# A change to a kernel

A Trainium2 kernel in raw Bass. Each change is traced through the code before it is run; then its result is given, and at the end why.

## The inputs

From the reference program:

~~~python
D_MODEL = 1024
BATCH = 1
SEQ = 512
DEPTH = 1
HEAD_DIM = 64
NSA_HEADS = 8
NSA_KV_GROUPS = 2
FOX_HEADS = 8
ROT_DIM = HEAD_DIM // 4
ROPE_THETA = 500000.0
CMP_BLOCK = 32
CMP_STRIDE = 16
SEL_BLOCK = 64
N_SEL = 8
WINDOW = 512
Q_BLOCK = 128
N_EXPERTS = 32
TOP_K = 4
D_FF = D_MODEL
SWIGLU_ALPHA = 1.702
SWIGLU_LIMIT = 7.0
MOE_BLOCK = 128
NORM_EPS = 1e-6
NEG = -1e30
FORCE_BONUS = 1e4
NSA_Q = NSA_HEADS * HEAD_DIM
NSA_KV = NSA_KV_GROUPS * HEAD_DIM
NSA_GATE = NSA_HEADS * 3
FOX_W = FOX_HEADS * HEAD_DIM
IN_SIZES = [NSA_Q, NSA_KV, NSA_KV, NSA_KV, NSA_KV, NSA_KV, NSA_KV, NSA_GATE, FOX_W, FOX_W, FOX_W, FOX_HEADS, D_MODEL, D_MODEL]
IN_COLS = sum(IN_SIZES)
IN_SPLITS = [int(v) for v in np.cumsum(IN_SIZES)[:-1]]
kernel_name = 'hybrid_nsa_fox_moe_block'
_drawn_inputs = setup_inputs
def setup_inputs(seed: int = 0) -> dict:
    key = jax.random.key(seed)
    ks = jax.random.split(key, 20)
    L, D, E, F = DEPTH, D_MODEL, N_EXPERTS, D_FF
    nrm = lambda k, shape: jax.random.normal(k, shape, jnp.float32)
    return {
        'x': nrm(ks[0], (BATCH, SEQ, D)),
        'positions': jax.random.randint(ks[1], (BATCH, 1), 0, 1024, jnp.int32) + jnp.arange(SEQ, dtype=jnp.int32)[None, :],
        'norm1_g': 1.0 + 0.02 * nrm(ks[2], (L, D)),
        'w_in': nrm(ks[3], (L, D, IN_COLS)) * D ** -0.5,
        'cmp_pos_emb': 0.1 * nrm(ks[4], (L, 2, CMP_BLOCK, HEAD_DIM)),
        'cmp_w1': nrm(ks[5], (L, 2, CMP_BLOCK * HEAD_DIM, HEAD_DIM)) * (CMP_BLOCK * HEAD_DIM) ** -0.5,
        'cmp_w2': nrm(ks[6], (L, 2, HEAD_DIM, HEAD_DIM)) * HEAD_DIM ** -0.5,
        'fox_f_bias': 2.0 + 0.5 * nrm(ks[7], (L, FOX_HEADS)),
        'w_proj_nsa': nrm(ks[8], (L, NSA_Q, D)) * NSA_Q ** -0.5,
        'w_proj_fox': nrm(ks[9], (L, FOX_W, D)) * FOX_W ** -0.5,
        'w_out': nrm(ks[10], (L, D, D)) * D ** -0.5,
        'norm2_g': 1.0 + 0.02 * nrm(ks[11], (L, D)),
        'router_w': nrm(ks[12], (L, D, E)) * D ** -0.5,
        'router_b': 0.01 * nrm(ks[13], (L, E)),
        'expert_w1': nrm(ks[14], (L, E, D, 2 * F)) * D ** -0.5,
        'expert_b1': 0.01 * nrm(ks[15], (L, E, 2 * F)),
        'expert_w2': nrm(ks[16], (L, E, F, D)) * F ** -0.5,
        'expert_b2': 0.01 * nrm(ks[17], (L, E, D)),
        'norm_f_g': 1.0 + 0.02 * nrm(ks[18], (D,)),
    }
def setup_inputs(seed=0):
    import zlib
    import numpy as np
    out = dict(_drawn_inputs(seed))
    spreads = {}
    factors = {'expert_b1': 8.0, 'expert_b2': 8.0, 'norm_f_g': 2.908}
    for name, (base, spread) in spreads.items():
        noise = np.random.default_rng([zlib.crc32(name.encode()), seed]).standard_normal(out[name].shape)
        drawn = base * np.exp(spread * noise) if base else spread * noise
        out[name] = __import__('jax').numpy.asarray(drawn.astype(out[name].dtype))
    for name, factor in factors.items():
        out[name] = (out[name] * factor).astype(out[name].dtype)
    return out
~~~

## The kernel

This version passes the check below. Parts that the changes do not touch are left out, as marked.

~~~python
from contextlib import ExitStack
import numpy as np
import concourse.bass as bass
from concourse import mybir
F32 = mybir.dt.float32
BF16 = mybir.dt.bfloat16
F16 = mybir.dt.float16
I32 = mybir.dt.int32
ALU = mybir.AluOpType
ACT = mybir.ActivationFunctionType
AX = mybir.AxisListType
P = 128
# ... lines 13 to 15 left out
NK = D // P
DH = 64
NH = 8
G = 2
HPG = NH // G
CB, CS = 32, 16
NC = (S - CB) // CS + 1
ROT = DH // 4
E = 32
TOPK = 4
F = D
TG = 32
# ... lines 28 to 34 left out
UP_B, DOWN_B = 512, 768
# ... lines 36 to 43 left out
N_VW = P + NH * 3 + NH
NCP = 32
P_OFF = {3: 0, 2: 512, 0: 896, 1: 1024}
P_LEN = 1280
PT_OFF = {0: 0, 1: 4, 3: 7, 2: 8}
# ... lines 49 to 57 left out
        self.eng, self.sem, self.n, self.turn = eng, sem, 0, 0
# ... lines 59 to 79 left out
        self.bank = dict(names)
        self.at = {}
# ... lines 82 to 102 left out
def hybrid_block(nc, x, positions, norm1_g, w_in, cmp_pos_emb, cmp_w1, cmp_w2, fox_f_bias, w_proj_nsa,
                 w_proj_fox, w_out, norm2_g, router_w, router_b, expert_w1, expert_b1, expert_w2,
                 expert_b2, norm_f_g, rope_freqs, out):
    with ExitStack() as ctx:
        def sb(name, shape, dt=F32):
            return ctx.enter_context(nc.sbuf_tensor(name, shape, dt))
        def sem(name):
            return ctx.enter_context(nc.semaphore(name))
# ... lines 111 to 170 left out
        ident = sb("ident", [P, P])
# ... lines 172 to 189 left out
        ps = ctx.enter_context(nc.psum_tensor("ps", [P, 8, 512], F32))
        o_bank = ps[:, O_BANK, :]
        def work(b):
            return ps[:, b, :]
        def scores(h, t):
            bank, at = {3: (3 * h, 0), 2: (3 * h + 1, 0), 0: (3 * h + 1, 384), 1: (SHARED, 2 * P * h)}[t]
            return ps[:, bank, at:at + P * (t + 1)]
        def turned_at(h, k):
            return ps[:, SHARED, 2 * P * h:2 * P * (h + 1)] if k == 2 else ps[:, 3 * h + k, :]
# ... lines 199 to 259 left out
        b_rows = pT_f[:, 0:UP_B + DOWN_B]
        b_cols = pT_f[:, UP_B + DOWN_B:2 * (UP_B + DOWN_B)]
        b_down = pT_f[:, 0:DOWN_B]
        b_last = [pT_f[:, DOWN_B:DOWN_B + 512], pcT[:, 0:256]]
# ... lines 264 to 293 left out
        gate_y = v_fox[:, 1, 0:2 * E].rearrange("p (n e) -> p n e", n=2)
# ... lines 295 to 307 left out
        yb = [v[:, 0:768] for v in halves(hT_f[:, 2048:4096])]
# ... lines 309 to 320 left out
        hc_g, hc_u = ([ps[:, at:at + NG, 256 * n:256 * n + 256] for at in (HC, HC_FIRST)] for n in range(2))
        Y_BANK, Y_LAST = 4, 6
        y_ps, y_last = (ps[:, at:at + 2, :].rearrange("p a b -> p (a b)")[:, 0:768] for at in (Y_BANK, Y_LAST))
        x2_half = x2_d.rearrange("a (h d) -> (a h) d", h=2)
        x2_quarter = x2_d.rearrange("a (h d) -> (a h) d", h=4)
        def turned_x2(u, c, end):
            return ps[:, 5 if u == 2 * NT - 1 and c >= 2 else u, c * P:end * P]
        def routed(t, n):
            return ps[:, 2 * t, n * E:(n + 1) * E]
        def table_of(e, end):
            return ps[0:CAP, 0 if end <= HOT_PARTS[0][1] else 1, 4 * e:4 * end].rearrange("p (e v) -> p e v", v=4)
        def late_of(e, end):
            return ps[0:CAP, 2, 3 * e:3 * end].rearrange("p (e v) -> p e v", v=3)
        b_up = mask[:, :]
        def bias_of(e, first, n):
            col = b_cols[:, first:first + n].rearrange("p (k e) -> p k e", e=E)
            return col[:, :, e:e + 1] if isinstance(e, int) else col[:, :, bass.ds(e, 1)]
        now_b = cmp_one[:, :, :, :].rearrange("p a b c -> p (a b c)")
        up_now, down_now = (now_b[:, 32 * n:32 * n + w // TG].unsqueeze(2) for n, w in enumerate((UP_B, DOWN_B)))
        def blocks(v):
            return v.rearrange("p (k m) -> p k m", m=TG)
        xs_f = xs[:, :, :].rearrange("p t d -> p (t d)")
        RESIDUAL = 6
        W1_FIRST, W1_SECOND, W1_LATER = (0, 1, 2, 3), (4, 5, 2, RESIDUAL), (4, 5, 2, 3)
        W2_SLOTS, W2_LAST = (0, 1), W1_LATER[0:2]
        def pair_slot(k):
            return xs_f if k == RESIDUAL else ring[:, 2 * k:2 * k + 2, :].rearrange("p c n -> p (c n)")
        def w1_slots(e):
            return {0: W1_FIRST, 1: W1_SECOND}.get(e, W1_LATER) if isinstance(e, int) else W1_LATER
        def slab(k, h):
            return pair_slot(k)[:, 2048 * h:2048 * h + 2048]
        def up_slab(k, h, j):
            return slab(k, h).rearrange("p (n j m) -> p n j m", n=2, j=4)[:, :, j, :]
        w_mix_loaded = [sem("w_mix_loaded%d" % b) for b in range(2)]
        w_o_loaded = sem("w_o_loaded")
        b_loaded = sem("b_loaded")
        router_loaded = sem("router_loaded")
        mix_full = sem("mix_full")
        mix_sig = sem("mix_sig")
        mix_free = sem("mix_free")
        mix_used = sem("mix_used")
# ... lines 362 to 379 left out
        up_taken, down_taken = sem("up_taken"), sem("down_taken")
        b_down_ready = sem("b_down_ready")
        y_summed = sem("y_summed")
        b_last_ready = sem("b_last_ready")
# ... lines 384 to 386 left out
        slabs_loaded = [sem("slabs_loaded%d" % b) for b in range(6)]
        w1_used = sem("w1_used")
        w2_used = sem("w2_used")
        now_ready = sem("now_ready")
        xg_loaded = [sem("xg_loaded%d" % b) for b in range(2)]
        xT_full = sem("xT_full")
        xg_taken = sem("xg_taken")
        count_taken = sem("count_taken")
        spread_full = sem("spread_full")
        xT_ready = sem("xT_ready")
# ... lines 397 to 403 stand in the diff
        y_ready = sem("y_ready")
        y_half_ready = sem("y_half_ready")
        y_stored = [sem("y_stored%d" % b) for b in range(2)]
        extra_ready = sem("extra_ready")
        ov_hot = sem("ov_hot")
        ov_now = sem("ov_now")
        ov_w = sem("ov_w")
# ... lines 411 to 426 left out
        def _(sp):
# ... lines 428 to 447 left out
            def load_gate(c, b):
                for n, at in enumerate((C_GN, C_GF)):
                    sp.dma_start(w_gate[b][n], w_in_v[:, :, bass.ds(at + P * c, P)]).then_inc(w_gate_loaded[b], 16)
# ... lines 451 to 470 left out
            def load_fox(j, part):
                at = (C_FQ, C_FK, C_FV)[part]
                sp.dma_start(w_fox[:, part, :, :], w_in_v[:, :, bass.ds(at + P * j, P)])\
# ... lines 474 to 483 left out
            def next_fox(fills, j):
                for part, name in enumerate(("fq", "fk", "fv")):
# ... lines 486 to 501 left out
            def load_mix(c, b):
                w, s = w_mix[b], w_mix_loaded[b]
                for a in range(G):
                    src = w_proj_nsa[0].rearrange("(a i d) n -> a d i n", a=G, d=DH)[a]
                    sp.dma_start(w["pn"][a * DH:(a + 1) * DH, :, :], src[:, :, bass.ds(P * c, P)]).then_inc(s, 16)
                src = w_proj_fox[0].rearrange("(k p) n -> p k n", p=P)
                sp.dma_start(w["pf"][:, :, :], src[:, :, bass.ds(P * c, P)]).then_inc(s, 16)
# ... lines 509 to 511 left out
            for q in range(4):
                rows = b_rows[TG * q:TG * q + TG, :]
                sp.dma_start(rows[:, 0:UP_B].rearrange("e (n m) -> e n m", n=2),
                             expert_b1[0].rearrange("e (n j m) -> j e n m", n=2, j=4)[q]).then_inc(b_loaded, 16)
                sp.dma_start(rows[:, UP_B:UP_B + 512], expert_b2[0][:, q % 2 * 512:q % 2 * 512 + 512]).then_inc(b_loaded, 16)
                sp.dma_start(rows[:, UP_B + 512:], expert_b2[0][:, 256 * q:256 * q + 256]).then_inc(b_loaded, 16)
# ... lines 518 to 528 left out
            def load_pair(e, u):
                if u < NK // 2:
                    src = expert_w1[0].rearrange("e (p u c) n -> e p u (c n)", p=P, c=2)
                else:
                    src = expert_w2[0].rearrange("e (p u c) n -> e p u (c n)", p=P, c=4)
                at = u % (NK // 2)
                slot = w1_slots(e)[u] if u < NK // 2 else W2_SLOTS[at]
                src = src[bass.ds(e, 1), :, at, :] if not isinstance(e, int) else src[e:e + 1, :, at, :]
                sp.dma_start(pair_slot(slot), src.rearrange("e p n -> (e p) n")).then_inc(slabs_loaded[u], 16)
# ... lines 538 to 555 left out
            for u in range(2):
                sp.wait_ge(slabs_loaded[u], 16)
# ... lines 558 to 563 left out
            sp.wait_ge(slabs_loaded[3], 16)
            load_pair(1, 3)
            for u in range(2):
                sp.wait_ge(w1_used, 2 * u + 2)
                load_pair(0, NK // 2 + u)
            sp.wait_ge(w1_used, 6)
            load_pair(1, 2)
            sp.wait_ge(w1_used, 8)
            sp.wait_ge(slabs_loaded[3], 32)
            load_pair(2, 3)
            for u in range(3):
                sp.wait_ge(w1_used, NK + 2 * u + 2)
                load_pair(2, u)
            def load_w1(e):
                for u in range(NK // 2):
                    sp.wait_ge(w1_used, NK * (e - 1) + 2 * u + 2)
                    load_pair(e, u)
            def load_w2(e):
                for u in range(2):
# ... lines 583 to 592 stand in the diff
                load_w2(e)
            load_last_w2()
            sp.wait_ge(x2_stored, 16 * (NT + 1))
            sp.dma_start(gf_b, norm_f_g.unsqueeze(0).partition_broadcast(P)).then_inc(pos_loaded, 16)
            sp.wait_ge(extra_ready, 1)
            total = sp.value_load(extra[0:1, NX:NX + 1], min_val=0, max_val=MAX_EXTRA)
            with sp.Fori(0, MAX_EXTRA) as o:
                with sp.If(total > o):
                    e = sp.value_load(extra[0:1, bass.ds(o, 1)], min_val=0, max_val=E - 1)
                    sp.wait_ge(w2_used, 4 * E - 2)
                    sp.wait_ge(ov_act, 2 * o + 2)
                    sp.sem_inc(sp_took, 1)
                    for c in range(NK):
                        src = expert_w1[0].rearrange("e (p c) n -> e p c n", p=P)[bass.ds(e, 1), :, c, :]
                        sp.dma_start(ring[:, c, :], src.rearrange("e p n -> (e p) n")).then_inc(ov_w, 16)
                    for c in range(4):
                        src = expert_w2[0].rearrange("e (p s k) n -> e p s (k n)", p=P, k=2)[bass.ds(e, 1), :, c, :]
                        sp.dma_start(ring[:, NK + c, :], src.rearrange("e p n -> (e p) n")).then_inc(ov_w, 16)
                    sp.wait_ge(ov_y, 32 * o + 32)
                    sp.sem_inc(sp_took, 1)
            for b in range(2):
                sp.wait_ge(y_stored[b], 32 * E // 2)
# ... lines 615 to 621 left out
        def _(pool):
# ... lines 623 to 626 left out
            step.link(pool.memset(ident[:, :], 0.0))
            pool.affine_select(out=ident[:, :], in_=ident[:, :], compare_op=ALU.not_equal, fill=1.0, base=0,
# ... lines 629 to 657 left out
            def rope_part(src):
                pool.tensor_tensor(ropeT, src, rope_cos[:, :], ALU.mult).then_inc(pool_rope, 1)
            pool.wait_ge(sines, 2)
            for n, src in enumerate((q_plain, q_rope)):
# ... lines 662 to 664 left out
                rope_part(src)
# ... lines 666 to 699 left out
            for q in range(4):
                step.link(pool.memset(half_of[TG * q:TG * q + TG, :], float(2 * (S + 1) + q % 2)))
                step.link(pool.memset(quarter_of[TG * q:TG * q + TG, :], float(4 * (S + 1) + q)))
                step.link(pool.memset(quarter_at[TG * q:TG * q + TG, :], float(4 * S + q)))
# ... lines 704 to 728 left out
            def now_gather(e, b):
                at = idx_q[:, e, :] if isinstance(e, int) else idx_q[:, bass.ds(e, 1), :].rearrange("p a g -> p (a g)")
                pool.tensor_copy(now_q[b], at).then_inc(now_ready, 1)
# ... lines 732 to 736 left out
            def now_scatter(e, b):
                for cols, now in ((idx_half, now_half), (idx_quarter, now_quarter)):
                    col = cols[:, e:e + 1] if isinstance(e, int) else cols[:, bass.ds(e, 1)]
                    pool.tensor_copy(now[b], col).then_inc(now_y_ready, 1)
            def scattered(b, count, halves=True):
                if halves:
                    scattered_halves(b)
                pool.indirect_dma_start(out=x2_quarter, out_offset=bass.IndirectOffsetOnAxis(ap=now_quarter[b], axis=0),
                                        in_=yb[b][:, 512:768], in_offset=None, bounds_check=4 * (S + 1) - 1, oob_is_err=False,
                                        compute_op=ALU.add).then_inc(y_stored[b], 16)
                pool.wait_ge(y_stored[b], 32 * count)
            def scattered_halves(b):
                pool.indirect_dma_start(out=x2_half, out_offset=bass.IndirectOffsetOnAxis(ap=now_half[b], axis=0),
                                        in_=yb[b][:, 0:512], in_offset=None, bounds_check=2 * (S + 1) - 1, oob_is_err=False,
                                        compute_op=ALU.add).then_inc(y_stored[b], 16)
# ... lines 752 to 791 left out
            with pool.Fori(0, MAX_EXTRA) as o:
                with pool.If(total > o):
                    for b in range(2):
                        pool.wait_ge(y_stored[b], 32 * E // 2)
# ... lines 796 to 800 left out
                    pool.indirect_dma_start(out=x2_half, out_offset=bass.IndirectOffsetOnAxis(ap=now_half[0], axis=0),
                                            in_=yb[0][:, 0:512], in_offset=None, compute_op=ALU.add).then_inc(ov_y, 16)
                    pool.indirect_dma_start(out=x2_quarter, out_offset=bass.IndirectOffsetOnAxis(ap=now_quarter[0], axis=0),
                                            in_=yb[0][:, 512:768], in_offset=None, compute_op=ALU.add).then_inc(ov_y, 16)
# ... lines 805 to 807 left out
        def _(act):
            def evacuated(fills, name, ops):
                b, n = fills(name)
                act.wait_ge(work_full[b], n + 1)
                for out_ap, at, *scale in ops:
                    src = at(work(b))
# ... lines 814 to 820 left out
            act.activation(xn[:, 2, :], xs[:, 2, :], ACT.Copy, scale=rs1[:, 2:3]).then_inc(third_normed, 1)
            pre = PreFills()
            act.wait_ge(small_loaded, 16)
            for c in range(0, NK, 2):
                b, n = pre("hT%d" % c)
                act.wait_ge(work_full[b], n + 1)
                act.activation(hT[:, c, :], work(b), ACT.Copy, scale=g1[:, c:c + 1]).then_inc(work_free[b], 1)
            for k, name in enumerate(("kc", "vc")):
                b, n = pre(name)
                act.wait_ge(work_full[b], n + 1)
                for g in range(G):
                    src = work(b)[g * DH:(g + 1) * DH, :]
                    act.activation(kv_c[0:DH, k, g, :], src, ACT.Copy).then_inc(act_step, 1)
                    last = act.activation(kv_c[DH:P, k, g, 0:S - 1], src[:, 1:S], ACT.Copy)
# ... lines 835 to 839 left out
            for name, dst in (("ks", q_plain), ("kw", q_rope)):
                b, n = pre(name)
                act.wait_ge(work_full[b], n + 1)
                act.activation(dst, work(b), ACT.Copy).then_inc(work_free[b], 1)
# ... lines 844 to 847 left out
            act.activation(v_sel[:, :, :], work(b).rearrange("p (t c) -> p t c", t=NT), ACT.Copy)\
               .then_inc(work_free[b], 1)
            for k in range(2):
                b, n = pre("vw%d" % k)
                act.wait_ge(work_full[b], n + 1)
                src, tt = work(b)[:, 0:2 * N_VW].rearrange("p (t n) -> p t n", t=2), slice(2 * k, 2 * k + 2)
                act.activation(lf[:, 0, tt, :], src[:, :, N_VW - NH:], ACT.Copy).then_inc(act_step, 1)
                act.activation(v_win[:, tt, :], src[:, :, 0:P], ACT.Copy).then_inc(act_step, 1)
                act.activation(gates[:, :, tt].rearrange("p n t -> p t n"), src[:, :, P:N_VW - NH], ACT.Sigmoid)\
                   .then_inc(work_free[b], 1)
            def take_gate(fills, c, n, name):
# ... lines 859 to 862 left out
                act.activation(dst, work(b), ACT.Copy).then_inc(work_free[b], 1)
# ... lines 864 to 867 left out
            act.activation(lf[:, 1, :, :], lf[:, 1, :, :], ACT.Exp, scale=-1.0).then_inc(func_ready, 1)
# ... lines 869 to 875 left out
            def take_q(fills, name, dst, scale):
                b, n = fills(name)
                act.wait_ge(work_full[b], n + 1)
                act.activation(dst, work(b), ACT.Copy, scale=scale).then_inc(work_free[b], 1)
# ... lines 880 to 889 left out
            def norm_hi(u):
                act.wait_ge(weights_ready, u + 1)
                for t in (1, 3):
                    p = probs[:, 1, P_OFF[t]:P_OFF[t] + P * (t + 1)]
                    act.activation(p, p, ACT.Copy, scale=wts[:, 1, t:t + 1]).then_inc(normed, 1)
            def take_pT_hi(u):
                act.wait_ge(pT_free, u + 1)
                for k in range(2):
                    act.wait_ge(turned_ready, 6 * u + 5 + k)
                    act.activation(pT[:, 1, k * S:(k + 1) * S], turned_at(1, k), ACT.Copy).then_inc(pT_hi_ready, 1)
# ... lines 900 to 905 left out
            def take_o(to, n, values):
                act.wait_ge(pT_free, values + 1)
                act.activation(to[:, n, :] if isinstance(n, int) else
                               to[:, bass.ds(n, 1), :].rearrange("p a s -> p (a s)"), o_bank, ACT.Copy).then_inc(o_free, 1)
# ... lines 910 to 952 left out
            for u in range(2 * NT):
                t, n = u // 2, u % 2
                half = slice(n * 512, (n + 1) * 512)
# ... lines 956 to 959 left out
                act.activation(x2T[u % 2][:, 0:m, :], turned_x2(u, 0, m).rearrange("p (c m) -> p c m", c=m), ACT.Copy)\
                   .then_inc(x2T_ready, 1)
                if n:
# ... lines 963 to 966 left out
                    act.activation(xn2[:, t, :], xs[:, t, :], ACT.Copy, scale=rs2[:, t:t + 1]).then_inc(x_normed, 1)
                    act.wait_ge(shifted, t + 1)
                    act.activation(expd[:, t, :], expd[:, t, :], ACT.Exp).then_inc(expd_ready, 1)
            def sigmoid(e):
                act.wait_ge(gt_ready, e + 1)
                act.activation(sg_b, gt_b, ACT.Sigmoid, scale=ALPHA).then_inc(sg_ready, 1)
            def take_y(e, b, k):
                act.wait_ge(y_summed, e + 1)
                if not (isinstance(k, int) and k == 0):
                    act.wait_ge(y_stored[b], 32 * k)
                act.wait_ge(idx_ready, 6)
                for n, cols in enumerate((slice(0, 512), slice(512, 768))):
                    gate = gate_y[:, n, e:e + 1] if isinstance(e, int) else gate_y[:, n, bass.ds(e, 1)]
                    ins = act.activation(yb[b][:, cols], b_down[:, cols], ACT.Copy, scale=gate)
                ins.then_inc(y_ready, 1)
            for e in range(3):
                sigmoid(e)
                if e:
                    take_y(e - 1, e - 1, 0)
            with act.Fori(0, (E - 4) // 2) as i:
                for b in range(2):
                    sigmoid(2 * i + b + 3)
# ... lines 989 to 994 stand in the diff
            with act.Fori(0, MAX_EXTRA) as o:
                with act.If(total > o):
                    for b in range(2):
                        act.wait_ge(y_stored[b], 32 * E // 2)
                    act.wait_ge(ov_dve, 4 * o + 2)
                    act.activation(sg_b, gt_b, ACT.Sigmoid, scale=ALPHA).then_inc(ov_act, 1)
# ... lines 1001 to 1003 left out
                    for n, cols in enumerate((slice(0, 512), slice(512, 768))):
                        ins = act.activation(yb[0][:, cols], b_down[:, cols], ACT.Copy, scale=now_gate[:, n:n + 1])
# ... lines 1006 to 1010 left out
            def rooted_pair(n):
                two = slice(2 * n, 2 * n + 2)
# ... lines 1013 to 1020 left out
        def _(pe):
            def bank(fills, name):
# ... lines 1023 to 1032 left out
            for t in range(NT):
# ... lines 1034 to 1037 left out
                for c in range(NK):
                    w, full = bank(pre, "hT%d" % c)
                    last = pe.transpose(w[:, t * P:(t + 1) * P], xn[:, t, c * P:(c + 1) * P], ident[:, :])
# ... lines 1041 to 1045 left out
            def small(at, n):
                return lambda c: w_small[:, c, at - C_KC:at - C_KC + n]
            pe.wait_ge(w_kv_loaded, 16)
            for name, at in (("kc", C_KC), ("vc", C_VC), ("ks", C_KS), ("kw", C_KW)):
                if name == "ks":
                    pe.wait_ge(w_small_loaded, 32)
                w, full = bank(pre, name)
                matmuls(w, small(at, P), first_hT if name == "kc" else lambda c: hT[:, c, :], NK).then_inc(full, 1)
            for name, src, n, tiles in (("vs", small(C_VS, P), P, range(NT)), ("vw0", small(C_VW, N_VW), N_VW, (0, 1)),
                                        ("vw1", small(C_VW, N_VW), N_VW, (2, 3))):
                w, full = bank(pre, name)
                for k, t in enumerate(tiles):
                    last = matmuls(w[:, k * n:(k + 1) * n], lambda c: hT[:, c, t * P:(t + 1) * P], src, NK)
                last.then_inc(full, 1)
            def project_gate(fills, name, b, n):
                w, full = bank(fills, name)
# ... lines 1062 to 1068 left out
            def swapped(fills, name, src):
                w, full = bank(fills, name)
                pe.sem_inc(pe_took, 1)
                pe.matmul(w, swap[:, :], src, start=True, stop=True).then_inc(full, 1)
# ... lines 1073 to 1075 left out
            w, full = bank(pre, "ffT")
            pe.wait_ge(lf_ready, 1)
            for t in range(NT):
                last = pe.transpose(w[0:NH, t * P:(t + 1) * P], lf[:, 2, t, :], ident[:, :])
# ... lines 1080 to 1082 left out
            w, full = bank(pre, "hkv")
# ... lines 1084 to 1093 left out
            w, full = bank(pre, "cq")
            pe.wait_ge(decay_ready, 1)
            for t in range(NT):
                last = pe.transpose(w[:, t * NH:(t + 1) * NH], decay[:, 0, t * P:(t + 1) * P], ident[0:NH, 0:NH])
            last.then_inc(full, 1)
            project_gates(2)
            w, full = bank(pre, "kcmp")
# ... lines 1101 to 1105 left out
            w, full = bank(pre, "vcmp")
# ... lines 1107 to 1110 left out
            def project_q(fills, n):
                pe.wait_ge(w_q_loaded, n)
                w, full = bank(fills, "q")
# ... lines 1114 to 1118 left out
            def scored(u, q, k):
                for h, t in SCORE_ORDER:
                    rows = slice(DH * h, DH * (h + 1))
# ... lines 1122 to 1125 left out
            def turned(u):
                pe.wait_ge(normed_lo, 4 * u + 4)
                for h, k in ((0, 0), (0, 1), (0, 2), (1, 2), (1, 0), (1, 1)):
                    if h == 0 and k == 2:
                        pe.wait_ge(normed, 4 * u + 4)
                    for n, (kt, t) in enumerate(PT_FILLS[k]):
                        last = pe.transpose(turned_at(h, k)[:, n * P:(n + 1) * P],
                                            probs[:, h, P_OFF[t] + kt * P:P_OFF[t] + (kt + 1) * P], ident[:, :])
                    last.then_inc(turned_ready, 1)
            def valued(u, v, first, last):
                for n, kt in enumerate((0, 1, 3, 2)):
# ... lines 1137 to 1140 left out
                    at = PT_OFF[kt] * P
                    for h in range(2):
                        ins = pe.matmul(o_bank[h * DH:(h + 1) * DH, kt * P:S], v[:, kt, h * DH:(h + 1) * DH],
                                        pT[:, h, at:at + S - kt * P], start=(first and n == 0), stop=(last and n == 3))
# ... lines 1145 to 1159 left out
            def part_q(fills, loaded, first, end):
                if first == 0:
                    pe.wait_ge(w_q_loaded, loaded)
# ... lines 1163 to 1259 left out
            with pe.Fori(0, NK // 2) as i:
                for b in range(2):
# ... lines 1262 to 1264 left out
                    matmuls(ps[:, 4 * b + 2, :], lambda c: w["pn"][:, c, :], lambda c: oT_nsa[:, c, :], PAIRS)
                    matmuls(ps[:, 4 * b + 3, :], lambda c: w["pf"][:, c, :], lambda c: oT_fox[:, c, :], PAIRS)\
# ... lines 1267 to 1269 left out
            def turn_x2(u):
                t, n = u // 2, u % 2
                pe.wait_ge(x2_ready, u + 1)
                for c in range(4):
                    ins = pe.transpose(turned_x2(u, c, c + 1), xs[:, t, (4 * n + c) * P:(4 * n + c + 1) * P], ident[:, :])
# ... lines 1275 to 1293 left out
            def fill_table(t, part):
# ... lines 1295 to 1297 left out
                if t == 0:
                    for bank_ in range(2):
                        pe.matmul(ps[0:CAP, bank_, 0:4 * E], one_hot[:, 0, :], no_value, start=True, stop=False,
                                  skip_group_check=True)
                for e in range(*(HOT_PARTS[part] if t == NT - 1 else (0, E))):
                    v = 1 if t == NT - 1 else 4
                    ins = pe.matmul(table_of(e, e + 1)[:, 0, 0:v], one_hot[:, e, :], value[:, t, e, 0:v],
                                    start=False, stop=(t == NT - 1), skip_group_check=True)
                ins.then_inc(table_full, 1)
            def fill_gates():
                pe.wait_ge(gates_ready, NT)
                pe.matmul(late_of(0, E).rearrange("p e v -> p (e v)"), one_hot[:, 0, :], no_value[:, 0:3 * E], start=True, stop=False,
                          skip_group_check=True)
                for e in range(E):
                    ins = pe.matmul(late_of(e, e + 1)[:, 0, :], one_hot[:, e, :], value[:, NT - 1, e, 1:4],
                                    start=False, stop=True, skip_group_check=True)
                ins.then_inc(table_full, 1)
            def spread_rows(bank_, first, n, rows):
                for at in range(2):
                    for q in range(4):
                        g = q // 2 if at == 0 else 2
                        ins = pe.matmul(ps[TG * q:TG * q + TG, bank_, first + at * n:first + (at + 1) * n],
                                        ident[0:CAP, TG * g:TG * g + TG], rows, start=True, stop=True, tile_position=(0, TG * q))
                return ins
            for u in range(2 * NT):
                t, n = u // 2, u % 2
                for k in range(NK):
                    if u == 0:
                        pe.wait_ge(mix_used, 2 + k + 1)
                    ins = pe.matmul(ps[:, u, :], mixT[:, k, t * P:(t + 1) * P], w_o[k][:, n * 512:(n + 1) * 512],
# ... lines 1328 to 1338 left out
            def keep_clock(n):
                for _ in range(n):
                    pe.matmul(ps[:, 3, 0:NK * E // 2], ident[:, :], w_r[:, 0:NK // 2, :].rearrange("p c e -> p (c e)"),
# ... lines 1342 to 1352 left out
            def turned_x(b):
                every = xg[b][0:CAP, :].rearrange("a (m c) -> a c m", c=NK)
                for n in range(2):
                    for c in range(4):
                        ins = pe.transpose(ps[:, 6 + n, c * CAP:(c + 1) * CAP], every[:, 4 * n + c, :], ident[0:CAP, 0:CAP])
# ... lines 1358 to 1362 left out
            def spread_slots():
                for g in range(NG):
                    for q in range(4):
                        ins = pe.matmul(ps[TG * q:TG * q + TG, 4, 256 + g * E:256 + (g + 1) * E],
                                        ident[0:CAP, TG * g:TG * g + TG], split[:, :, 0], start=True, stop=True,
                                        tile_position=(0, TG * q))
# ... lines 1369 to 1371 left out
            def up(b, slots, loaded, used, hc=HC):
                for c in range(NK):
                    loaded(c)
                    for g in range(NG):
                        for j in range(4):
                            ins = pe.matmul(wide(ps[TG * j:TG * j + TG, hc + g, :]), xT[b][:, g, c, :],
                                            up_slab(slots[c // 2], c % 2, j),
                                            start=(c == 0), stop=(c == NK - 1), tile_position=(0, TG * j))
                    used(c, ins)
            def down_halves(b, c, rows, bank=Y_BANK):
# ... lines 1382 to 1394 stand in the diff
                    j = c // 2
                    if c % 2 == 0:
                        loaded(j)
                    down_halves(b, c, slab(slots[j // 2], j % 2))
                    ins = down_quarters(b, c, slab(slots[j // 2], j % 2))
# ... lines 1400 to 1412 stand in the diff
            def expert(e, b, before):
                if isinstance(e, int) and e == 1:
                    pe.wait_ge(rows_ready, 1)
                elif before:
                    pe.wait_ge(hc_free, e)
                def used(c, ins):
                    ins.then_inc(w1_used, 1)
# ... lines 1420 to 1428 left out
                up(b, w1_slots(e), lambda c: pe.wait_ge(slabs_loaded[c // 2], 16 * e + 16) if c % 2 == 0 else None, used,
                   HC if before else HC_FIRST)
                if before:
                    second(e - 1, 1 - b)
            def second(e, b):
                pe.wait_ge(gT_ready, e + 1)
                if not (isinstance(e, int) and e == 0):
                    pe.wait_ge(y_ready, e)
                else:
                    pe.wait_ge(idx_ready, 6)
# ... lines 1439 to 1447 stand in the diff
            expert(0, 0, False)
            expert(1, 1, True)
            expert(2, 0, True)
            with pe.Fori(0, (E - 4) // 2) as i:
                expert(2 * i + 3, 1, True)
                expert(2 * i + 4, 0, True)
            expert(E - 1, 1, True)
            second_last(1)
            pe.wait_ge(extra_ready, 1)
            pe.wait_ge(y_ready, E)
            total = pe.value_load(extra[0:1, NX:NX + 1], min_val=0, max_val=MAX_EXTRA)
            with pe.Fori(0, MAX_EXTRA) as o:
                with pe.If(total > o):
                    e = pe.value_load(extra[0:1, bass.ds(o, 1)], min_val=0, max_val=E - 1)
                    pe.wait_ge(ov_hot, o + 1)
                    for t in range(NT):
                        ins = pe.matmul(ps[0:CAP, 4, 0:4], one_hot[:, t, :], value[:, t, bass.ds(e, 1), :].rearrange("p a v -> p (a v)"),
# ... lines 1465 to 1478 left out
        def _(dve):
# ... lines 1480 to 1511 left out
            for k, shift in enumerate((0.0, 0.25)):
# ... lines 1513 to 1523 left out
            step.link(dve.tensor_tensor(lf[:, 0, :, :], lf[:, 0, :, :],
                                        f_bias[:, :].unsqueeze(1).broadcast_to([P, NT, NH]), ALU.add))
# ... lines 1526 to 1572 left out
            for g in range(G):
                rows, cols = slice(DH * g, DH * (g + 1)), slice(NCP * g, NCP * g + NC)
                last = dve.tensor_copy(kT_cmp[rows, cols], work(b)[rows, cols])
# ... lines 1576 to 1578 left out
            for g in range(G):
                rows, cols = slice(NCP * g, NCP * g + NC), slice(DH * g, DH * (g + 1))
                last = dve.tensor_copy(v_cmp[rows, cols], work(b)[rows, cols])
# ... lines 1582 to 1622 left out
            def take_pT(u):
# ... lines 1624 to 1628 left out
                dve.tensor_copy(pT[:, :, 2 * S:P_LEN], ps[:, SHARED, :].rearrange("p (h c) -> p h c", h=2)).then_inc(pT_ready, 1)
# ... lines 1630 to 1691 left out
            def spread_up(e, at):
                dve.tensor_copy(up_now, bias_of(e, 0, UP_B)).then_inc(up_taken, 1)
                dve.wait_ge(up_taken, at + 1)
                dve.transpose(blocks(b_up), up_now.broadcast_to([P, UP_B // TG, TG])).then_inc(b_up_ready, 1)
            def spread_down(e, at):
                dve.tensor_copy(down_now, bias_of(e, UP_B, DOWN_B)).then_inc(down_taken, 1)
                dve.wait_ge(down_taken, at + 1)
                dve.transpose(blocks(b_down), down_now.broadcast_to([P, DOWN_B // TG, TG])).then_inc(b_down_ready, 1)
            def turn_bias(c):
                if c == 2:
                    dve.wait_ge(b_loaded, 16 * 12)
                    dve.transpose(blocks(b_cols), blocks(b_rows)).then_inc(bias_turned, 1)
# ... lines 1704 to 1706 left out
            for c in range(NK):
# ... lines 1708 to 1710 left out
                dve.tensor_tensor(gate_sig[b], gate_sig[b], ps[:, 4 * b + 2:4 * b + 4, :], ALU.mult).then_inc(mix_free, 1)
# ... lines 1712 to 1715 left out
            dve.tensor_tensor(w_r, w_r, g2.unsqueeze(2).broadcast_to([P, NK, E]), ALU.mult).then_inc(w_r_ready, 1)
            dve.wait_ge(consts2, 4)
            def add_x(u):
# ... lines 1719 to 1721 left out
                dve.tensor_tensor(sl, sl, ps[:, u, :], ALU.add).then_inc(x2_ready, 1)
# ... lines 1723 to 1751 left out
            def weigh(t):
                one = slice(t, t + 1)
# ... lines 1754 to 1768 left out
            def mark(t, part):
                first, end = HOT_PARTS[part] if t == NT - 1 else (0, E)
                wide = [P, end - first, CAP]
                dve.tensor_tensor(one_hot[:, first:end, :], slot_no.unsqueeze(1).broadcast_to(wide),
                                  placed_at[:, t, first:end].unsqueeze(2).broadcast_to(wide), ALU.is_equal).then_inc(hot_ready, 1)
# ... lines 1774 to 1776 left out
            def take_quarters():
                dve.wait_ge(spread_full, 1)
                dve.tensor_scalar(idx_q.rearrange("p e g -> p g e"), ps[:, 4, 256:256 + NG * E].rearrange("p (g e) -> p g e", g=NG),
# ... lines 1780 to 1791 left out
            def take_gates():
# ... lines 1793 to 1796 left out
                for n, ins in enumerate(joined(row_of[:, 1, :], [split[:, :, v] for v in range(1, 4)])):
# ... lines 1798 to 1829 left out
            def slot_rows(to_half, to_quarter, halves_, quarters_, signal):
                dve.tensor_scalar(to_half, halves_, 2.0, half_of, ALU.mult, ALU.add).then_inc(signal, 1)
                dve.tensor_scalar(to_quarter, quarters_, 4.0, quarter_of, ALU.mult, ALU.add).then_inc(signal, 1)
            def after_first():
                dve.wait_ge(table_full, NT + 4)
                at = [ps[:, 4, E * n:E * (n + 1)] for n in range(4)]
                slot_rows(idx_half, idx_quarter, at[0], at[2], idx_ready)
                for n in range(2):
                    dve.tensor_copy(gate_y[:, n, :], at[2 * n + 1]).then_inc(idx_ready, 1)
            def count_extra():
# ... lines 1840 to 1846 left out
                step.link(dve.tensor_tensor(ov[0], cum.unsqueeze(1).broadcast_to(wide),
                                            ov_o.unsqueeze(2).broadcast_to(wide), ALU.is_le))
                step.link(dve.tensor_tensor(ov[1], ov[0], many.unsqueeze(1).broadcast_to(wide), ALU.mult))
# ... lines 1850 to 1855 left out
            def scaled(b, n, signal):
                dve.tensor_tensor(xT[b][:, :, 4 * n:4 * n + 4, :].rearrange("p g c m -> p c g m"),
                                  ps[:, 6 + n, 0:4 * CAP].rearrange("p (c g m) -> p c g m", c=4, g=NG),
                                  g2k[:, 4 * n:4 * n + 4].unsqueeze(2).unsqueeze(3).broadcast_to([P, 4, NG, TG]),
                                  ALU.mult).then_inc(signal, 1)
# ... lines 1861 to 1864 left out
            def take_x(e, b, landed):
# ... lines 1866 to 1868 left out
                dve.tensor_tensor(xT[b], xT[b], g2k.unsqueeze(1).unsqueeze(3).broadcast_to([P, NG, NK, TG]), ALU.mult)\
# ... lines 1870 to 1872 left out
            def biased(to, half, n):
                return dve.tensor_tensor(to, half, b_up[:, 256 * n:256 * n + 256].unsqueeze(1).broadcast_to([P, NG, 256]), ALU.add)
# ... lines 1875 to 1878 left out
            def expert(e, b, landed):
                dve.wait_ge(w1_used, NK * e + NK)
# ... lines 1881 to 1888 left out
                dve.wait_ge(glu_ready, 4 * e + 3)
                dve.sem_inc(hc_free, 1)
                if landed is not None:
                    take_x(e + 1, 1 - b, landed)
                dve.wait_ge(sg_ready, e + 1)
                dve.tensor_tensor(sg_b, sg_b, gt_b, ALU.mult).then_inc(glu_ready, 1)
                dve.wait_ge(glu_ready, 4 * e + 4)
# ... lines 1896 to 1918 stand in the diff
            take_quarters()
            count_extra()
            take_gates()
            take_x(1, 1, gather)
            expert(0, 0, None)
            spread_up(1, 1)
            after_first()
            with dve.Fori(0, E // 2 - 1) as i:
# ... lines 1927 to 1936 stand in the diff
                with dve.If(total > o):
                    for b in range(2):
                        dve.wait_ge(y_stored[b], 32 * E // 2)
                    take(ov_over, o + 1)
                    e = dve.value_load(extra[0:1, bass.ds(o, 1)], min_val=0, max_val=E - 1)
                    spread_up(e, E + o)
                    spread_down(e, E + o)
# ... lines 1944 to 1946 left out
                    dve.tensor_tensor(one_hot[:, 0:NT, :], slot_no.unsqueeze(1).broadcast_to([P, NT, CAP]),
                                      ov_at.unsqueeze(2).broadcast_to([P, NT, CAP]), ALU.is_equal).then_inc(ov_hot, 1)
                    dve.wait_ge(ov_pe, 5 * o + 1)
                    dve.tensor_scalar(now_x[0][0:CAP, :], ps[0:CAP, 4, 0:1], -1.0, float(S), ALU.mult, ALU.add).then_inc(ov_now, 1)
                    dve.tensor_copy(ov_split[0:CAP, :], ps[0:CAP, 4, 0:4]).then_inc(ov_part, 1)
                    dve.wait_ge(ov_part, 13 * o + 2)
                    for n, ins in enumerate(valid_row(ov_row[0:CAP, 0:1], ov_split[0:CAP, 0:1], ov_pad[0:CAP, 0:1])):
                        ins.then_inc(ov_part, 1)
                        dve.wait_ge(ov_part, 13 * o + 3 + n)
                    for n, ins in enumerate(joined(ov_row[0:CAP, 1:2], [ov_split[0:CAP, v:v + 1] for v in range(1, 4)])):
# ... lines 1957 to 1960 left out
                    slot_rows(now_half[0], now_quarter[0], ps[:, 4, 4:5], ps[:, 4, 6:7], ov_now)
                    for n in range(2):
                        dve.tensor_copy(now_gate[:, n:n + 1], ps[:, 4, 5 + 2 * n:6 + 2 * n]).then_inc(ov_now, 1)
# ... lines 1964 to 1970 left out
                    for n, (to, half) in enumerate(((gt_b, hc_g[0]), (up_b, hc_u[0]))):
# ... lines 1972 to 1975 left out
                    dve.wait_ge(ov_part, 13 * o + 11)
                    dve.sem_inc(ov_dve, 1)
                    dve.wait_ge(ov_act, 2 * o + 3)
                    dve.tensor_tensor(sg_b, sg_b, gt_b, ALU.mult).then_inc(ov_part, 1)
                    dve.wait_ge(ov_part, 13 * o + 12)
                    dve.scalar_tensor_tensor(act_b, up_b, 1.0, sg_b, ALU.add, ALU.mult).then_inc(ov_part, 1)
# ... lines 1982 to 1988 stand in the diff
                dve.wait_ge(squares, 3 * NT + 2 * n + 1)
                mean_square(ss2[:, two], ss2[:, two], EPS).then_inc(mean_sq, 1)
            def roots(n):
                two = slice(2 * n, 2 * n + 2)
                dve.wait_ge(root, n + 1)
                step.link(dve.reciprocal(rs2[:, two], tmp3[:, two]))
# ... lines 1995 to 2013 left out
_INS = ["x", "positions", "norm1_g", "w_in", "cmp_pos_emb", "cmp_w1", "cmp_w2", "fox_f_bias", "w_proj_nsa",
        "w_proj_fox", "w_out", "norm2_g", "router_w", "router_b", "expert_w1", "expert_b1", "expert_w2",
# ... lines 2016 to 2030 left out
~~~

## The check

Each version is built for the chip and then run in the instruction-level simulator with its race detector on. The run must end, and the outputs must be finite and agree with the reference within bounds. A version can fail by a data race, a semaphore race, a deadlock, NaN or inf, wrong values, a read of memory that it has not written, or a refusal by the build. The simulator fills memory that was never written with NaN and refuses most reads of bytes that still belong to an earlier tile.

## Change 1, to the kernel above

~~~diff
--- before.py
+++ after.py
@@ -397,7 +397,6 @@
         gt_ready = sem("gt_ready")
         hc_free = sem("hc_free")
         third_root, third_normed = sem("third_root"), sem("third_normed")
-        last_loaded = [sem(f"last_loaded{u}") for u in range(2)]
         sg_ready = sem("sg_ready")
         act_ready = sem("act_ready")
         gT_ready = sem("gT_ready")
@@ -583,10 +582,10 @@
                     sp.wait_ge(w2_used, 4 * (e - 1) + 2 * u + 2)
                     load_pair(e, NK // 2 + u)
             def load_last_w2():
-                for u in range(2):
-                    src = expert_w2[0].rearrange("e (p u c) n -> e p u (c n)", p=P, c=4)[E - 1:E, :, u, :]
-                    sp.wait_ge(w1_used, NK * (E - 1) + 2 * u + 2)
-                    sp.dma_start(pair_slot(W2_LAST[u]), src.rearrange("e p n -> (e p) n")).then_inc(last_loaded[u], 16)
+                for s in range(NK // 2):
+                    src = expert_w2[0].rearrange("e (p s c) n -> e p s (c n)", p=P, c=2)[E - 1:E, :, s, :]
+                    sp.wait_ge(w1_used, NK * (E - 1) + s // 2 * 2 + 2)
+                    sp.dma_start(slab(W2_LAST[s // 2], s % 2), src.rearrange("e p n -> (e p) n")).then_inc(slabs_loaded[s], 16)
             load_w2(1)
             with sp.Fori(2, E - 1) as e:
                 load_w1(e + 1)
@@ -989,6 +988,10 @@
                     take_y(2 * i + b + 2, b, i + 1)
             sigmoid(E - 1)
             take_y(E - 2, 0, E // 2 - 1)
+            act.wait_ge(y_stored[1], 32 * (E // 2 - 1))
+            for n, (cols, signal) in enumerate(((slice(0, 512), y_half_ready), (slice(512, 768), y_ready))):
+                act.wait_ge(w2_used, 4 * E - 3 + n)
+                act.activation(yb[1][:, cols], y_last[:, cols], ACT.Copy, scale=gate_y[:, n, E - 1:E]).then_inc(signal, 1)
             act.wait_ge(extra_ready, 1)
             total = act.value_load(extra[0:1, NX:NX + 1], min_val=0, max_val=MAX_EXTRA)
             act.sem_inc(ov_act, 2)
@@ -1382,13 +1385,15 @@
                 for q in range(4):
                     at = c % 2 * D + (q % 2) * 512
                     ins = pe.matmul(ps[TG * q:TG * q + TG, bank, :], gT[b][:, q // 2, c, :], rows[:, at:at + 512],
-                                    start=(c == 0), stop=(c == NK - 1), tile_position=(0, TG * q))
+                                    start=(c == 0 and bank == Y_BANK), stop=(c == NK - 1), tile_position=(0, TG * q),
+                                    skip_group_check=(bank != Y_BANK))
                 return ins
             def down_quarters(b, c, rows, bank=Y_BANK + 1):
                 for q in range(4):
                     at = c % 2 * D + q * 256
                     ins = pe.matmul(ps[TG * q:TG * q + TG, bank, 0:256], gT[b][:, 2, c, :], rows[:, at:at + 256],
-                                    start=(c == 0), stop=(c == NK - 1), tile_position=(0, TG * q))
+                                    start=(c == 0 and bank == Y_BANK + 1), stop=(c == NK - 1), tile_position=(0, TG * q),
+                                    skip_group_check=(bank != Y_BANK + 1))
                 return ins
             def down(b, slots, loaded, used):
                 for c in range(NK):
@@ -1400,13 +1405,20 @@
                     if c % 2:
                         used(j, ins)
             def down_last(b, slots, loaded, used):
-                for c in range(NK):
+                early = NK - 2
+                for c in range(early):
                     j = c // 2
                     if c % 2 == 0:
                         loaded(j)
+                    down_halves(b, c, slab(slots[j // 2], j % 2), Y_LAST)
+                    if c < NK // 2:
+                        down_quarters(b, c, slab(slots[j // 2], j % 2), Y_LAST + 1)
+                loaded(early // 2)
+                for c in range(early, NK):
+                    j = c // 2
                     ins = down_halves(b, c, slab(slots[j // 2], j % 2), Y_LAST)
                 used(NK // 2 - 2, ins)
-                for c in range(NK):
+                for c in range(NK // 2, NK):
                     j = c // 2
                     ins = down_quarters(b, c, slab(slots[j // 2], j % 2), Y_LAST + 1)
                 used(NK // 2 - 1, ins)
@@ -1439,9 +1451,11 @@
                 down(b, W2_SLOTS, lambda s: pe.wait_ge(slabs_loaded[(NK + s) // 2], 16 * e + 16) if s % 2 == 0 else None,
                      lambda s, ins: ins.then_inc(w2_used, 1))
             def second_last(b):
+                pe.wait_ge(b_last_ready, 2)
+                for n, w in enumerate((512, 256)):
+                    pe.matmul(ps[:, Y_LAST + n, 0:w], ident[:, :], b_last[n], start=True, stop=False, skip_group_check=True)
                 pe.wait_ge(gT_ready, E)
-                down_last(b, W2_LAST, lambda s: pe.wait_ge(last_loaded[s // 2], 16) if s % 2 == 0 else None,
-                          lambda s, ins: ins.then_inc(w2_used, 1))
+                down_last(b, W2_LAST, lambda s: pe.wait_ge(slabs_loaded[s], 16 * E + 16), lambda s, ins: ins.then_inc(w2_used, 1))
             pe.wait_ge(count_taken, 1)
             turn_first_x()
             keep_clock(2)
@@ -1896,23 +1910,17 @@
                 dve.scalar_tensor_tensor(act_b, up_b, 1.0, sg_b, ALU.add, ALU.mult).then_inc(act_ready, 1)
                 dve.wait_ge(act_ready, e + 1)
                 turn_act(b).then_inc(gT_ready, 1)
-            def sum_y(e):
-                spread_down(e, e)
+            def sum_y(e, at):
+                spread_down(e, at)
                 dve.wait_ge(b_down_ready, e + 1)
                 dve.wait_ge(w2_used, 4 * e + 4)
                 dve.tensor_tensor(b_down, y_ps, b_down, ALU.add).then_inc(y_summed, 1)
-            def last_y():
-                dve.wait_ge(y_ready, E - 1)
-                spread_down(E - 1, E - 1)
-                dve.wait_ge(b_down_ready, E)
-                for n, cols in enumerate((slice(0, 512), slice(512, 768))):
-                    dve.tensor_scalar(b_last[n], b_down[:, cols], gate_y[:, n, E - 1:E], None, ALU.mult).then_inc(b_last_ready, 1)
-                dve.wait_ge(b_last_ready, 2)
-                dve.wait_ge(y_stored[1], 32 * (E // 2 - 1))
-                for n, (cols, signal) in enumerate(((slice(0, 512), y_half_ready), (slice(512, 768), y_ready))):
-                    dve.wait_ge(w2_used, 4 * E - 3 + n)
-                    dve.scalar_tensor_tensor(yb[1][:, cols], y_last[:, cols], gate_y[:, n, E - 1:E], b_last[n],
-                                             ALU.mult, ALU.add).then_inc(signal, 1)
+            def spread_last():
+                dve.tensor_copy(down_now, bias_of(E - 1, UP_B, DOWN_B)).then_inc(down_taken, 1)
+                dve.wait_ge(down_taken, E - 1)
+                for n, blocks_ in enumerate((slice(0, 16), slice(16, 24))):
+                    dve.transpose(blocks(b_last[n]), now_b[:, 32 + blocks_.start:32 + blocks_.stop].unsqueeze(2).broadcast_to(
+                        [P, blocks_.stop - blocks_.start, TG])).then_inc(b_last_ready, 1)
             gather = 16 * NG
             take_first_x()
             weigh(NT - 1)
@@ -1927,10 +1935,10 @@
                 for b, e, landed in ((1, 2 * i + 1, gather * i + gather + 16), (0, 2 * i + 2, gather * i + 2 * gather)):
                     expert(e, b, landed)
                     spread_up(e + 1, e + 1)
-                    sum_y(e - 1)
+                    sum_y(e - 1, e - 1)
             expert(E - 1, 1, None)
-            sum_y(E - 2)
-            last_y()
+            spread_last()
+            sum_y(E - 2, E - 1)
             total = dve.value_load(extra[0:1, NX:NX + 1], min_val=0, max_val=MAX_EXTRA)
             dve.wait_ge(gT_ready, E)
             with dve.Fori(0, MAX_EXTRA) as o:
@@ -1982,7 +1990,7 @@
                     dve.wait_ge(ov_part, 13 * o + 13)
                     turn_act(0).then_inc(ov_dve, 1)
                     dve.wait_ge(ov_pe, 5 * o + 5)
-                    dve.wait_ge(b_down_ready, E + o + 1)
+                    dve.wait_ge(b_down_ready, E + o)
                     dve.tensor_tensor(b_down, y_ps, b_down, ALU.add).then_inc(ov_dve, 1)
             def means(n):
                 two = slice(2 * n, 2 * n + 2)
~~~

### Trace

1. The hunks in order:
- The semaphores `last_loaded[0..1]` are dropped.
- `load_last_w2` now issues four DMAs instead of two, into the halves of pair slots 4 and 5, and each increments `slabs_loaded[s]`, s = 0..3.
- ScalarE gets the last output: it reads PSUM banks 6 and 7, scales by `gate_y`, writes `yb[1]`, and signals `y_half_ready` and `y_ready`.
- `down_halves`/`down_quarters` set `start` only for banks 4 and 5.
- `down_last` is reordered.
- `second_last` seeds banks 6 and 7 with `b_last` through `ident` and waits on `slabs_loaded[s] >= 16*E+16`.
- DVE: `sum_y(e, at)`, `spread_last` in place of `last_y`, and new counts for `down_taken` and `b_down_ready`.

2. Addresses of the new loads. Formerly `(p u c)`, c=4: row = 8p+4u+c. Now `(p s c)`, c=2: row = 8p+2s+c, into `slab(W2_LAST[s//2], s%2)`, 2048 elements each. For c=5 in `down_last`, j=2, slab(5,0), second row: 8p+5, as before. The data layout is unchanged.

3. Slot reuse. `W2_LAST` is `W1_LATER[0:2]` = (4, 5). Expert 31's w1 pairs 0 and 1 sit there. The wait is `w1_used >= 8*31 + s//2*2 + 2`: s=0,1 wait 250 (c=0,1 of expert 31 done, slot 4 read), s=2,3 wait 252 (c=2,3 done, slot 5 read). No bytes are overwritten early.

4. Semaphore reuse: is `slabs_loaded[s]` quiet when the new DMA is issued? For expert e, `load_pair(e, u)` adds 16 to `slabs_loaded[u]`, so expert 31's pair u takes it from 496 to 512, and PE waits `slabs_loaded[c // 2] >= 16*31+16 = 512` at c = 0, 2, 4, 6.
- s=0: issued after `w1_used >= 250`. PE reached that only after passing the wait of 512 on `slabs_loaded[0]`. Ordered.
- s=1: also issued after 250. That count comes from the matmuls of c=1. The wait on `slabs_loaded[1] >= 512` stands at c=2, after them. Nothing has shown pair 1 of expert 31 to have landed.
- s=2: issued after 252, from c=3. PE's wait on `slabs_loaded[2] >= 512` is at c=4.
- s=3: issued after 252. PE's wait on `slabs_loaded[3] >= 512` is at c=6.

5. Does an earlier SP wait close that? The last trip of `Fori(2, E-1)` has e=30: `load_w1(31)` then `load_w2(30)`. `load_w1(31)` waits `w1_used` up to 8*30+8 = 248, before issuing pair 3. `load_w2(30)` waits `w2_used` up to 4*29+4 = 120, which belongs to PE's `second(29)`, ahead of `up` for expert 31. Neither says anything about expert 31's pairs having landed. SP then goes straight into `load_last_w2()`. There is no wait on `slabs_loaded[1..3]` reaching 512.

6. Would queue order do it? Both DMAs are issued from SP. The Trainium skill's DMA page states that completion is not FIFO per issuing engine, and that two in-flight DMAs sharing one semaphore let a wait pass from the later one's engine completions before the earlier has fully landed. So PE's wait of 512 on `slabs_loaded[1]` can be met by, say, 10 increments of pair 1 and 6 of the last w2 slab 1. PE would then read slot 5 partly stale. The wait can be met by different increments.

7. The steady loop as contrast: `load_w1(e)` waits `w1_used >= 8(e-1)+2u+2` for the same u whose semaphore it increments, so PE's wait for the previous value on that u has passed. At the start, `sp.wait_ge(slabs_loaded[3], 32)` stands before `load_pair(2, 3)`, whose slot 3 was already freed by `w1_used >= 8`; that wait serves only the semaphore. The new loads for s=1..3 have no counterpart. The old code used `last_loaded`, each incremented once, and could not mix.

8. Seed and accumulation. `ident.T @ b_last[n]` with `start=True` covers all 128 partitions of bank 6 (512) and bank 7 (256 columns), setting the bits in all four quadrants. Later matmuls have start=False and add. Banks 4 and 5 keep `start=(c == 0)`. `down_last`: halves c=0..5 then 6,7; quarters c=0..3 then 4..7. Each contributes once. The result (bias + y) * gate equals the old formula.

9. Seed operands. `b_last[0]` is `pT_f` 768..1280, `b_last[1]` is `pcT` 0..256; `b_down` is 0..768, disjoint. `spread_last` transposes `now_b` columns 32..48 and 48..56, the 24 columns of `down_now`. PE waits `b_last_ready >= 2`. Banks 6 and 7 last held expert 0's `up` output, read by DVE before it raised `hc_free`, which PE waits for ahead of expert 2's `up`.

10. DVE counts. `sum_y(0..29)` bring `down_taken` to 30; `spread_last` makes 31 and waits E-1 = 31. `sum_y(30, 31)` makes 32 and waits 32. `b_down_ready` is 31 after it, and the wait is e+1 = 31. In the overflow, trip o reaches 31+o+1 = 32+o, matching `E + o`; `down_taken` reaches 33+o, matching at+1. The copy into `down_now` in `sum_y(30, 31)` follows the `spread_last` transposes with no wait on `b_last_ready`; it is a write after a read on one in-order engine, a smaller doubt than step 6.

11. ScalarE tail. `w2_used` before is 4*31 = 124; `used(2)` gives 125 = 4E-3 and `used(3)` gives 126 = 4E-2. ScalarE reads bank 6 after 125 while PE writes bank 7, different banks. `y_stored[1] >= 480` guards `yb[1]`. `y_ready` reaches 32 = E, as PE waits. No cycle: the seed needs only `spread_last`, which follows DVE's expert 31.

12. Forecast. Counts, data layout and arithmetic agree, so a value failure or a hang is not expected on a normal schedule. The fault is structural: the increments of the last w2 DMAs for s=1..3 are not ordered with PE's waits for 512 on the same semaphores, nor with the increments of expert 31's own w1 loads. The race detector should report a semaphore race.

Verdict before the run: it fails with a semaphore race (chance of passing: 7 in 100).

### Result

The version failed with a semaphore race.

~~~text
SemaphoreRace: PE (I-3806) waits for semaphore $210 slabs_loaded1 >= 512, which can be met by SP (I-355) (incremented it to 512) and also by SP (I-397) (incremented it to 528): on hardware the wait may pass after either.
~~~

## Trying a fix

Steps 4 to 6 found this: PE's I-3806 waits `slabs_loaded1 >= 512`; SP's I-355 reaches 512, and I-397, from `load_last_w2`, 528. A repair that keeps the last loads on `slabs_loaded[s]` must order each last slab's increment after its semaphore's 512, for s = 2 and 3 too; a wait in the shared loop covers every slab.

~~~diff
--- before.py
+++ after.py
@@ -586,4 +586,5 @@
                     src = expert_w2[0].rearrange("e (p s c) n -> e p s (c n)", p=P, c=2)[E - 1:E, :, s, :]
                     sp.wait_ge(w1_used, NK * (E - 1) + s // 2 * 2 + 2)
+                    sp.wait_ge(slabs_loaded[s], 16 * E)
                     sp.dma_start(slab(W2_LAST[s // 2], s % 2), src.rearrange("e p n -> (e p) n")).then_inc(slabs_loaded[s], 16)
             load_w2(1)
~~~

All 32 increments of 16 on `slabs_loaded[s]` are issued before this wait for 512, so it cannot deadlock. The increment to 528 then follows everything that PE's wait counted, which makes it safe. Slot reuse keeps its `w1_used` waits. The remaining risk is a hidden second fault, such as the unguarded rewrite of `down_now` after `spread_last`; one in-order engine makes that unlikely. Chance of passing: 88 in 100.

The patched version failed with a data race.

~~~text
RaceCondition: Single-core race (core 0)
WRITE(cmp_one) without proper synchronization with prior op READ(cmp_one) which is DVE instruction #1074, but this WRITE is only synchronized with DVE instructions through #1073.
Prior Instruction I-5500 : DVE StreamTranspose wait:S[down_taken]>=31 out=[dt.float32@pT_set+768:[[2560, 128], [1, 512]]] in=[dt.float32@cmp_one_set+32:[[256, 128], [1, 16], [0, 32]]]  update:S[b_last_ready]++1
Current Instruction I-5502 : DVE TensorCopy out=[dt.float32@cmp_one_set+32:[[256, 128], [1, 24]]] in=[dt.float32@pT_set+1822:[[2560, 128], [32, 24]]]  update:S[down_taken]++1
~~~

### A second try, on top of the first

The semaphore race on `slabs_loaded1` is gone; the data race that it hid now shows. The write, I-5502, is the `tensor_copy` into `down_now` inside `sum_y(E - 2, E - 1)`. The earlier read, I-5500, is the first `dve.transpose` of `spread_last`, which reads 16 columns from 32 of `cmp_one` and raises `b_last_ready`. The copy rewrites 24 columns from 32. No wait on `b_last_ready` stands between them; change 1 dropped the one that `last_y` had. In `sum_y` the wait on `b_down_ready` guards each later copy. Step 10 and the first forecast took the in-order engine as enough, which was wrong. The repair can wait for both transposes, count 2, before the copy; the end of `spread_last` is the nearest place.

~~~diff
--- before.py
+++ after.py
@@ -1923,4 +1923,5 @@
                     dve.transpose(blocks(b_last[n]), now_b[:, 32 + blocks_.start:32 + blocks_.stop].unsqueeze(2).broadcast_to(
                         [P, blocks_.stop - blocks_.start, TG])).then_inc(b_last_ready, 1)
+                dve.wait_ge(b_last_ready, 2)
             gather = 16 * NG
             take_first_x()
~~~

The wait stands after the loop, so the two transposes bring `b_last_ready` to 2 with nothing else needed, and it cannot hang. It covers I-5500 and the second transpose before the copy in `sum_y`. Later copies into `down_now` follow a wait on `b_down_ready`. The remaining risk is another hidden race in the reordered tail, on `yb[1]` or banks 6 and 7, where the printed waits appear complete. Chance of passing: 86 in 100.

The patched version passed the check.

The pass confirms both waits together. The first try ran the first wait alone, and the semaphore race was then no longer reported; the second was not tested alone, and the patched version was not run on a chip. The patch cures both faults and keeps the change. It gives up issuing s = 1 to 3 before expert 31's matching pairs land; for s = 0 the wait is redundant. "dropped the one that `last_y` had": that wait ordered the `b_last` writes before their reads, not this copy.

## Why change 1 failed

The deciding rule is in the message and in the Trainium skill's page on DMA: a wait must not be satisfiable by the increments of a load that it does not count. Early engine completions of a later DMA can fill the count before the earlier one has landed, which was seen on trn2. A chip could therefore read stale w1 bytes in slot 5. Before the change, the last loads had `last_loaded`, which nothing else incremented.

The second fault has its own rule, borne out by the run between the tries. The check does not take program order on DVE as proof that an earlier read has finished; a write over bytes that were read needs a wait or an explicit drain that shows that the read has finished. Before the change, the wait on `b_down_ready` stood between each transpose of `down_now` and the next copy into it. `spread_last` signals `b_last_ready` instead, so the wait on `b_down_ready` in `sum_y(29, 29)` comes too early to cover its transposes.

The trace in hindsight. The verdict before the run was right. Step 4 decided it, with 250 against the c = 2 wait, and steps 5 and 6 closed the ways out. The message names only `slabs_loaded1`; by the same code s = 2 and s = 3 race too, though no run reported them. Step 10 saw the second place as well, the copy in `sum_y(30, 31)` with no wait on `b_last_ready`, but ranked it as a smaller doubt because one in-order engine does both. Once the semaphore race was mended, the check reported that place as a data race, so it was a fault of its own and the forecast named one fault where there were two. The patched version waits at both places.

To carry over. When a DMA is moved onto a semaphore that earlier loads share, check that the gate before its issue proves that the value before its own has been reached or waited for; a gate that only frees the destination buffer may come too early. When a reader signals a new semaphore, check that the next writer of its source waits on that one, or on another that shows that the read has finished, even on the same engine.
